# A change to a kernel

A Trainium2 kernel in raw Bass. Each change is traced through the code before it is run; then its result is given, and at the end why.

## The inputs

From the reference program:

~~~python
D_MODEL = 1024
BATCH = 1
SEQ = 256
DEPTH = 1
EPS = 1e-5
HYENA_WIDTH = D_MODEL // 2
SHORT_CONV = 3
FILTER_EMB_DIM = 17
FILTER_BANDS = (FILTER_EMB_DIM - 1) // 2
FILTER_HIDDEN = 64
DECAY_TARGET = 1e-2
FAST_DECAY_PCT = 0.3
SLOW_DECAY_PCT = 1.5
ATTN_HEADS = 4
ATTN_HEAD_DIM = 64
ATTN_V_DIM = 2 * ATTN_HEAD_DIM
ATTN_WIDTH = ATTN_HEADS * ATTN_V_DIM
Q_BLOCK = 128
N_BRANCHES = 2
IN_COLS = 3 * HYENA_WIDTH + 3 * ATTN_WIDTH + N_BRANCHES * D_MODEL
N_EXPERTS = 32
TOP_K = 4
D_EXPERT = D_MODEL
SWIGLU_LIMIT = 7.0
SWIGLU_ALPHA = 1.702
EXPERT_BLOCK = 256
kernel_name = "hybrid_hyena_diffattn_moe_adaln"
~~~

The reference program's inputs, by name, type and shape:

~~~text
x: float32 [1, 256, 1024]
c: float32 [1, 1024]
w_ada: float32 [1, 1024, 6144]
b_ada: float32 [1, 6144]
norm_mix_g: float32 [1, 1024]
w_in: float32 [1, 1024, 5120]
b_in: float32 [1, 5120]
hy_conv_w: float32 [1, 3, 1536]
hy_conv_b: float32 [1, 1536]
filt_w1: float32 [1, 17, 64]
filt_b1: float32 [1, 64]
filt_w2: float32 [1, 64, 64]
filt_b2: float32 [1, 64]
filt_w3: float32 [1, 64, 64]
filt_b3: float32 [1, 64]
filt_w4: float32 [1, 64, 1024]
filt_freq: float32 [1, 64]
hy_d_skip: float32 [1, 512]
lambda_qk: float32 [1, 4, 64]
attn_subln_g: float32 [1, 128]
w_hy_out: float32 [1, 512, 1024]
w_attn_out: float32 [1, 512, 1024]
w_mix_out: float32 [1, 1024, 1024]
norm_ffn_g: float32 [1, 1024]
w_router: float32 [1, 1024, 32]
b_router: float32 [1, 32]
w_gate_up: float32 [1, 32, 1024, 2048]
b_gate_up: float32 [1, 32, 2048]
w_down: float32 [1, 32, 1024, 1024]
b_down: float32 [1, 32, 1024]
final_norm_g: float32 [1024]
~~~

## The kernel

This version passes the check below. Parts that the changes do not touch are left out, as marked.

~~~python
import math
from contextlib import ExitStack
import concourse.bass as bass
from concourse import mybir
F32 = mybir.dt.float32
I32 = mybir.dt.int32
U32 = mybir.dt.uint32
ALU = mybir.AluOpType
ACT = mybir.ActivationFunctionType
AX = mybir.AxisListType
P = 128
D = 1024
L = 256
TT = L // P
KD = D // P
HW = 512
CT = HW // P
HEADS = 4
E = 32
TOPK = 4
FE = 1024
SLOTS = 64
ITEMS = 48
EXTRA = ITEMS - E
EPS = 1e-5
LAM_INIT = 0.2
SLOPES = [2.0 ** (-8.0 * (h + 1) / HEADS) for h in range(HEADS)]
TWO_PI = 2.0 * math.pi
TAB = {}
# ... lines 30 to 34 left out
TABW = _at
# ... lines 36 to 70 left out
def build(nc, a, out):
    with ExitStack() as ctx:
        regions = {}
        top = [0]
        def region(name, words):
            regions[name] = (top[0], words)
            top[0] += words
        for name, words in (
                ("ring", 24576), ("dft", 1024), ("inv", 1024), ("qm", 2048), ("ur", 12 * 258), ("uc", 3072),
                ("kf", 2560), ("x", 2048), ("adr", 1536), ("on", 512), ("xn", 2048), ("ht", 2048),
                ("kt", 1024), ("ve", 1024), ("sc", 1024), ("at", 512), ("ab", 512),
                ("g1b", 1024), ("g2b", 1024), ("gub", 1024),
                ("tab", TABW), ("prm", 128), ("prmT", 128), ("lam", 256), ("bv", 512), ("br", 32),
                ("cs", 256), ("mask", 128), ("modc", 48), ("tiny", 1040)):
            region(name, words)
        arena = ctx.enter_context(nc.sbuf_tensor("arena", [P, top[0]], F32))
        table_i = ctx.enter_context(nc.sbuf_tensor("table_i", [1, 64], I32))
        ps = ctx.enter_context(nc.psum_tensor("ps", [P, 8, 512], F32))
        def at(name, off=0, words=None):
            o, w = regions[name]
            words = w - off if words is None else words
            assert off + words <= w, name
            return arena[:, o + off:o + off + words]
        def tab(name):
            o, w = TAB[name]
            return at("tab", o, w)
        def span(name, off, words):
            o = regions[name][0] + off
            return arena[:, o:o + words]
# ... lines 100 to 102 left out
        NJ, NC = 4, 2
# ... lines 104 to 110 left out
        Y = at("ur", 0, 2048).rearrange("p (f c) -> p f c", f=4)
# ... lines 112 to 138 left out
        cs = at("cs").rearrange("p (k r) -> p k r", k=KD)
        wr = at("lam").rearrange("p (k e) -> p k e", k=KD)
        wr_scaled = at("cs").rearrange("p (k e) -> p k e", k=KD)
        modc = at("modc").rearrange("p (g q j) -> p g q j", g=3, q=4)
# ... lines 143 to 147 left out
        tiny_at = [0]
        def tiny(words):
            o = tiny_at[0]
            tiny_at[0] += words
            return at("tiny", o, words)
        ss, rs, ss4 = tiny(2), tiny(2), tiny(4)
# ... lines 154 to 166 left out
        M = tiny(64).rearrange("p (t e) -> p t e", t=TT)
        G = tiny(64).rearrange("p (t e) -> p t e", t=TT)
# ... lines 169 to 181 left out
        GT = oh_words
        hTp = at("ht", 0, 1024).rearrange("p (k s) -> p k s", k=KD)
        Sel = at("ht", 1024, 256).rearrange("p (t s) -> p t s", t=TT)
        Wt = at("ht", 1280, 256).rearrange("p (t s) -> p t s", t=TT)
        Wtmp = at("ht", 1536, 256).rearrange("p (t s) -> p t s", t=TT)
        Pw = at("ht", 1792, 256).rearrange("p (t q) -> p t q", t=TT)
        actT = tab("dist").rearrange("p (j s) -> p j s", j=4)
        u_sb, s_sb, g_sb = at("kf", 2024, 512), at("g1b", 0, 512), at("g1b", 512, 512)
        t_sb = act_o = u_sb
        mask = at("mask").rearrange("p (i s) -> p i s", i=2)
        fin = at("xn").rearrange("p (t d) -> p t d", t=TT)
        zT = at("sc", 0, 256)
        w1, w2, w3 = at("sc", 256, 64), at("sc", 320, 64), at("sc", 384, 64)
        hid = at("qm", 0, 256)
        ang, turns = at("kt", 0, 256), at("kt", 256, 256)
        C_C, C_BHY, C_BQ, C_BK, C_BG, C_W, C_CB, C_DS, C_SG, C_F = 0, 8, 20, 24, 28, 44, 80, 92, 96, 97
        def col(c, p0=0, p1=P):
            return prmT[p0:p1, c:c + 1]
        def sem(name):
            return ctx.enter_context(nc.semaphore(name))
        names = """tab_in x_in prm_in filt_in decay_in dft_in inv_in ada_in lam_in bv_in br_in wr_in gain_in
# ... lines 203 to 207 left out
            u_ps u_sb v_sb vT_rdy vt_ps vt_sb V_ps Y_rdy yT_ps yhy_rdy lam_a lam_e
            s_ps s_sb negm_rdy exp_done a_rdy aT_ps aT_sb o_ps o_sq on_rdy oT_ps oT_sb
            rb_ps rb_sb pj_ps pj_sb gat_rdy mix_ps x1_rdy x2_rdy x1_sq  x1T_ps bc_sb x1T_dve x1T_act exc_sb
            log_ps top_rdy top_exp m_rdy rank_ps cnt_ps cnt_sb ex_ps g_all gt_ps gt_sb tables sel0_rdy m01_rdy ga0_act ga0_dve
            consumed tr_done sc_done ga_done pt_done
            g_rdy sig_rdy act_rdy actT_rdy y_rdy ga_sb pt_sb sel_rdy wt_rdy mask_rdy
            sc_tile fin_sq fin_rdy dve_step act_step dve_loop pool_step""".split()
        S = {n: sem(n) for n in names}
        s_front = [sem(f"front_in{j}") for j in range(6)]
        s_slot = [sem(f"slot_in{k}") for k in range(11)]
        s_last = [sem(f"last_down_in{c}") for c in range(4)]
        pj_bank = (0, 1, 4, 5)
        class Steps:
            def __init__(self, eng, s, base=0):
                self.eng, self.s, self.base, self.n = eng, s, base, 0
            def __call__(self, ins):
                ins.then_inc(self.s, 1)
                self.n += 1
                self.eng.wait_ge(self.s, self.base + self.n)
            def start(self, ins):
                ins.then_inc(self.s, 1)
                self.n += 1
        def sig(eng, ins, name, value):
            ins.then_inc(S[name], 1)
            eng.wait_ge(S[name], value)
# ... lines 233 to 253 left out
        def block_view(b):
            kind = b[0]
            k = {"ada": 2, "in": 8, "hy": 4, "att": 4, "mix": 4}[kind]
            return ring[where[b] % 6].rearrange("p (k n) -> p k n", k=k)
        w_gu, w_dn = a["w_gate_up"], a["w_down"]
        in8, in9, hy, att, mix0, mix1 = (ring[where[b] % 6] for b in blocks[-6:])
        slots = [in8, span("dft", 0, 4096), in9, hy, att, span("ur", 4096, 4096), span("kt", 0, 4096), mix0, mix1,
                 span("ur", 0, 4096), span("x", 0, 4096)]
        NS = len(slots)
        A0, DA, B0, DB, PAIR = 0, NJ, NJ + NC, 2 * NJ + NC, 2 * (NJ + NC)
        FIXED = E // 2 - 1
        fixed_slot = [(PAIR * FIXED + i) % NS for i in range(DB)]
        uses_before = [sum(n % NS == k for n in range(PAIR * FIXED)) for k in range(NS)]
        def place(p, i):
            if isinstance(p, int):
                n = PAIR * p + i
                return slots[n % NS], s_slot[n % NS], 16 * (n // NS + 1)
            k = fixed_slot[i]
            return slots[k], s_slot[k], p * 16 + 16 * (uses_before[k] + 1 - FIXED)
        def piece(c):
            return slots[fixed_slot[DA + c // 2]][:, 2048 * (c % 2):2048 * (c % 2 + 1)]
        def used(p, i):
            return p * PAIR + i
        fgB = slots[fixed_slot[A0]][:, 0:D]
        junk = slots[fixed_slot[A0 + 1]][:, 0:2048]
        block = ctx.enter_context(nc.Block())
        @block.sync
        def _(sp):
            def wait_used(b):
                kind, i, j = b
                if kind == "ada":
# ... lines 285 to 302 left out
            for n, b in enumerate(blocks):
# ... lines 304 to 308 left out
                elif n == 2:
                    sp.dma_start(dft, a["t_dft"].rearrange("(t p) f -> p t f", p=P)).then_inc(S["dft_in"], 16)
            def gate_up(place_, expert, j):
                dst, landed, _ = place_
                src = w_gu[expert, j] if isinstance(expert, int) else w_gu[bass.ds(expert, 1), j]\
                    .rearrange("o p n -> p (o n)")
                sp.dma_start(dst, src).then_inc(landed, 16)
            def down(place_, expert, c):
                dst, landed, _ = place_
                src = w_dn[expert, c] if isinstance(expert, int) else w_dn[bass.ds(expert, 1), c]\
                    .rearrange("o p n -> p (o n)")
                sp.dma_start(dst, src).then_inc(landed, 16)
            wait_used(blocks[-6])
            gate_up(place(0, 0), 0, 0)
# ... lines 323 to 340 left out
            down(place(0, DB), 1, 0)
            def free(p, i):
                sp.wait_ge(S["consumed"], used(p, i - NS + 1))
            def pair_of(p, e_a, e_b):
                for j in range(NJ):
                    free(p, A0 + j)
                    gate_up(place(p, A0 + j), e_a, j)
                for c in range(NC):
                    if isinstance(p, int):
                        free(p, DA + c)
                    else:
                        sp.wait_ge(S["consumed"], used(p, c - 1))
                    down(place(p, DA + c), e_a, c)
                for j in range(NJ):
                    free(p, B0 + j)
                    gate_up(place(p, B0 + j), e_b, j)
                if isinstance(p, int):
                    for c in range(NC):
                        free(p, DB + c)
                        down(place(p, DB + c), e_b, c)
                else:
                    for c in range(4):
                        sp.wait_ge(S["consumed"], used(p, DA + c // 2 + 1))
                        sp.dma_start(piece(c), w_dn[bass.ds(e_b, 1), c // 2, :, 2048 * (c % 2):2048 * (c % 2 + 1)]
                                     .rearrange("o p n -> p (o n)")).then_inc(s_last[c], 16)
            def expert_of(index):
                return sp.value_load(table_i[0:1, bass.ds(index, 1)], min_val=0, max_val=E - 1)
            free(0, DB + 1)
            down(place(0, DB + 1), 1, 1)
            for p in range(1, FIXED):
                pair_of(p, 2 * p, 2 * p + 1)
            sp.wait_ge(S["tables"], 2)
            n_pairs = sp.value_load(table_i[0:1, 48:49], min_val=E // 2, max_val=ITEMS // 2)
            with sp.Fori(FIXED, n_pairs) as p:
                pair_of(p, expert_of(p * 2), expert_of(p * 2 + 1))
            q = sp.value_load(table_i[0:1, 49:50], min_val=E // 2 - 1, max_val=ITEMS // 2 - 1)
            sp.wait_ge(S["consumed"], used(q, DA))
            sp.dma_start(fgB, a["final_norm_g"][:].partition_broadcast(P)).then_inc(S["fg_in"], 16)
            for t in range(TT):
                for h in range(2):
                    sp.wait_ge(S["fin_rdy"], 2 * t + h + 1)
                    sp.dma_start(out[0, t * P:(t + 1) * P, 512 * h:512 * (h + 1)], fin[:, t, 512 * h:512 * (h + 1)])\
                        .then_inc(S["out_done"], 16)
            sp.wait_ge(S["out_done"], 16 * TT * 2)
        @block.gpsimd
        def _(pool):
            nc.gpsimd.memset(prm, 0.0).then_inc(S["prm_zero"], 1)
            pool.wait_ge(S["filt_sb"], TT)
            pool.wait_ge(S["kB_ps"], 2)
            nc.gpsimd.memset(uraw[:, :, 0:1], 0.0).then_inc(S["pad_zero"], 1)
            nc.gpsimd.memset(uraw[:, :, 257:258], 0.0).then_inc(S["pad_zero"], 1)
        @block.tensor
        def _(pe):
            mm = pe.matmul
            def bank(b, n=512, o=0):
                return ps[:, b, o:o + n]
            def front_in(b):
                n = where[b]
                pe.wait_ge(s_front[n % 6], 16 * (n // 6 + 1))
                return block_view(b)
# ... lines 401 to 403 left out
            pe.wait_ge(S["filt_in"], 16 * 5)
            mm(ps[0:64, 0, 0:256], w1[0:17, :], zT[0:17, :], start=True, stop=True).then_inc(S["f1_ps"], 1)
            pe.wait_ge(S["hid_1"], 1)
            mm(ps[0:64, 1, 0:256], w2[0:64, :], hid[0:64, :], start=True, stop=True).then_inc(S["f2_ps"], 1)
            pe.wait_ge(S["hid_2"], 1)
            mm(ps[0:64, 2, 0:256], w3[0:64, :], hid[0:64, :], start=True, stop=True).then_inc(S["f3_ps"], 1)
            def ada_first(b, js):
                for j in js:
# ... lines 412 to 425 left out
            def ada_cols(g, b):
                for j in range(4):
                    last = pe.transpose(bank(b, 128, j * 128), adr[g][:, j * P:(j + 1) * P], ident)
                return last
# ... lines 430 to 439 left out
            for s in range(2):
                for t in range(TT):
                    mm(bank(4 + 2 * s + t), hid[0:64, t * P:(t + 1) * P], w4[0:64, s * HW:(s + 1) * HW],
                       start=True, stop=True).then_inc(S["f4_ps"], 1)
            ada_first(3, (1,))
            pe.wait_ge(S["xn_rdy"], 1)
# ... lines 446 to 614 left out
            def mixed(t, c0, n, k):
                return mm(bank(7 if c0 == 768 else 2 * t + c0 // 512, n), merged[:, k, t * P:(t + 1) * P],
                          mix[k // 4][:, k % 4, c0:c0 + n], start=(k == 0), stop=(k == KD - 1), skip_group_check=True)
# ... lines 618 to 665 left out
            def add_x1(t, h):
                mm(bank(2 * t + h), ident, x1[:, t, h * 512:(h + 1) * 512], start=True, stop=False, skip_group_check=True)
# ... lines 668 to 677 left out
            pe.wait_ge(S["gub_in"], 32)
            pe.wait_ge(S["mask_rdy"], 1)
            biases(0)
            add_x1(1, 0)
# ... lines 682 to 698 left out
            def expert_sums():
                pe.wait_ge(S["cnt_sb"], 2)
                mm(bank(1, 48, 384), cntT2[0:E, :], tri[0:E, 0:48], start=True, stop=True).then_inc(S["ex_ps"], 1)
            def gather(p):
                pe.wait_ge(S["sel_rdy"], p + 1)
                for half in range(2):
                    b = 7 - half
                    if half and isinstance(p, int) and p == 1:
                        pe.wait_ge(S["gt_sb"], 1)
                    for kk in range(4):
                        k = 4 * half + kk
                        for t in range(TT):
                            last = mm(bank(b, 128, kk * 128), xn[:, t, k * P:(k + 1) * P], Sel[:, t, :],
                                      start=(t == 0), stop=(t == TT - 1))
                    last.then_inc(S["ga_done"], 1)
            def gate_up_block(p, s, j):
                w, landed, count = place(p, (B0 if s else A0) + j)
                pe.wait_ge(landed, count)
                for kk in range(2):
                    k = 2 * j + kk
                    for b in range(2):
                        for h in range(2):
                            o = kk * 2048 + b * 1024 + h * 512
                            last = mm(ps[64 * h:64 * h + 64, 4 + b, :], hTp[:, k, s * 64:(s + 1) * 64],
                                      w[:, o:o + 512], start=False, stop=(k == KD - 1))
                last.then_inc(S["consumed"], 1)
            def gate_up(p, s):
                biases(s)
                for j in range(NJ):
                    gate_up_block(p, s, j)
            def act_transpose():
                for j in range(4):
                    last = pe.transpose(bank(7, 128, j * 128), act_o[:, j * P:(j + 1) * P], ident)
                last.then_inc(S["tr_done"], 1)
            def down(pieces):
                n = KD // len(pieces)
                for c, (rows, landed, count) in enumerate(pieces):
                    pe.wait_ge(landed, count)
                    for qq in range(n):
                        q = n * c + qq
                        lhs = actT[:, q % 4, (q // 4) * 64:(q // 4) * 64 + 64]
                        for h in range(2):
                            last = mm(ps[64 * h:64 * h + 64, 6, :], lhs,
                                      rows[:, qq * D + h * 512:qq * D + (h + 1) * 512],
                                      start=(q == 0), stop=(q == 7))
                    if q % 4 == 3:
                        last.then_inc(S["consumed"], 1)
            def scatter(stop):
                for t in range(TT):
                    for h in range(2):
                        last = mm(bank(2 * t + h), Pw[:, t, :], y[:, h * 512:(h + 1) * 512],
                                  start=False, stop=stop, skip_group_check=True)
                    if stop and t < TT - 1:
                        last.then_inc(S["sc_tile"], 1)
                last.then_inc(S["sc_done"], 1)
            def place_weights():
                for t in range(TT):
                    last = pe.transpose(bank(7, 128, t * 128), Wt[:, t, :], ident)
                last.then_inc(S["pt_done"], 1)
            pe.wait_ge(S["sel0_rdy"], 1)
            gather0(0, 0)
            gather0(0, 1)
            pe.wait_ge(S["sel_rdy"], 1)
            gather0(1, 0).then_inc(S["ga_done"], 1)
            gather0(1, 1).then_inc(S["ga_done"], 1)
            for j in range(NJ):
                if j % 2:
# ... lines 766 to 769 left out
                if j < 2:
                    gather0(0, j + 2)
                    gather0(1, j + 2).then_inc(S["ga_done"], 1)
                if j == 0:
                    counts()
# ... lines 775 to 783 left out
            def down_bias():
                pe.wait_ge(S["gt_sb"], 1)
                pe.wait_ge(S["bd_sb"], 1)
                for t in range(TT):
                    for h in range(2):
                        mm(bank(2 * t + h), GT[64:64 + E, t * P:(t + 1) * P], b_down[64:64 + E, h * 512:(h + 1) * 512],
                           start=False, stop=False, skip_group_check=True)
            def down_a(p):
                pe.wait_ge(S["act_rdy"], p * 2 + 1)
                act_transpose()
                pe.wait_ge(S["actT_rdy"], p * 2 + 1)
                down([place(p, DA + c) for c in range(NC)])
            def gate_up_b(p):
                gate_up(p, 1)
                pe.wait_ge(S["y_rdy"], p * 2 + 1)
                if isinstance(p, int) and p == 0:
                    expert_weights_turned()
                gather(p + 1)
            def down_b(p):
                pe.wait_ge(S["ga_sb"], p * 2 + 1)
                pe.wait_ge(S["act_rdy"], p * 2 + 2)
                act_transpose()
                pe.wait_ge(S["actT_rdy"], p * 2 + 2)
                pe.wait_ge(S["wt_rdy"], p + 1)
                place_weights()
                pe.wait_ge(S["ga_sb"], p * 2 + 2)
                if isinstance(p, int):
                    down([place(p, DB + c) for c in range(NC)])
                else:
                    down([(piece(c), s_last[c], p * 16 + 16 * (1 - FIXED)) for c in range(4)])
            down_a(0)
            gate_up_b(0)
            down_b(0)
            def pair_of(p):
                pe.wait_ge(S["mask_rdy"], p + 1)
                gate_up(p, 0)
                pe.wait_ge(S["y_rdy"], p * 2)
                pe.wait_ge(S["pt_sb"], p)
                scatter(False)
                down_a(p)
                gate_up_b(p)
                down_b(p)
            for p in range(1, FIXED):
                pair_of(p)
            down_bias()
            pe.wait_ge(S["tables"], 2)
            n_pairs = pe.value_load(table_i[0:1, 48:49], min_val=E // 2, max_val=ITEMS // 2)
            with pe.Fori(FIXED, n_pairs) as p:
                pair_of(p)
            pe.wait_ge(S["y_rdy"], n_pairs * 2)
            pe.wait_ge(S["pt_sb"], n_pairs)
            scatter(True)
        @block.scalar
        def _(act):
            A = nc.scalar.activation
            step = Steps(act, S["act_step"])
            for dst, name in ((zT[0:17, :], a["t_z"]), (w1[0:17, :], a["filt_w1"][0]), (w2[0:64, :], a["filt_w2"][0]),
                              (w3[0:64, :], a["filt_w3"][0]), (w4[0:64, :], a["filt_w4"][0])):
                act.dma_start(dst, name).then_inc(S["filt_in"], 16)
            act.dma_start(x, a["x"][0].rearrange("(t p) d -> p t d", p=P)).then_inc(S["x_in"], 16)
            for q in range(4):
# ... lines 845 to 859 left out
            def sine(n):
                act.wait_ge(S[f"ang_{n}"], 1)
                A(hid[0:64, :], ang[0:64, :], ACT.Sin).then_inc(S[f"hid_{n}"], 1)
# ... lines 863 to 865 left out
            for t in range(TT):
                A(xn[:, t, :], x[:, t, :], ACT.Square, accum_out=ss[:, t:t + 1]).then_inc(S["x_sq"], 1)
            bias_rows(1)
            bias_rows(2)
# ... lines 870 to 950 left out
            def row_squares(t, h, ready):
# ... lines 952 to 954 left out
                A(squares, x1[:, t, 512 * h:512 * (h + 1)], ACT.Square,
                  accum_out=ss4[:, 2 * t + h:2 * t + h + 1]).then_inc(S["x1_sq"], 1)
            def columns_in(t, half):
                act.wait_ge(S["x1T_ps"], 1 + t + half * t)
                A(hT[:, 4 * half:4 * half + 4, t * P:(t + 1) * P],
                  ps[:, 5, :].rearrange("p (k t) -> p k t", k=4), ACT.Copy).then_inc(S["x1T_act"], 1)
            row_squares(0, 0, 1)
            row_squares(0, 1, 2)
# ... lines 963 to 966 left out
            for n in range(2):
                act.wait_ge(S["ga_done"], 2 * n + 1)
                for c in range(2):
                    k = 4 * n + c
                    last = A(hTp[:, k, :], ps[:, 7, (2 * n + c) * P:(2 * n + c + 1) * P], ACT.Identity, scale=gs2(k), bias=sh2(k))
                last.then_inc(S["ga0_act"], 1)
            act.wait_ge(S["top_rdy"], 1)
            A(gexp, gexp, ACT.Exp).then_inc(S["top_exp"], 1)
            def sigmoid(i):
                act.wait_ge(S["g_rdy"], i + 1)
                A(s_sb, g_sb, ACT.Sigmoid, scale=1.702).then_inc(S["sig_rdy"], 1)
            def act_copy(i):
                act.wait_ge(S["tr_done"], i + 1)
                A(actT.rearrange("p j s -> p (j s)"), ps[:, 7, :], ACT.Copy).then_inc(S["actT_rdy"], 1)
            def gathered_half(p, half):
                act.wait_ge(S["ga_done"], p * 2 + (half + 3))
                for kk in range(4):
                    k = 4 * half + kk
                    last = A(hTp[:, k, :], ps[:, 7 - half, kk * P:(kk + 1) * P], ACT.Identity,
                             scale=gs2(k), bias=sh2(k))
                last.then_inc(S["ga_sb"], 1)
            def gathered(p):
                for half in range(2):
                    gathered_half(p, half)
            def pair_of(p):
                sigmoid(p * 2)
                act_copy(p * 2)
                sigmoid(p * 2 + 1)
                if isinstance(p, int) and p == 0:
                    act.wait_ge(S["gt_ps"], 1)
                    A(GT[64:64 + E, :], ps[0:E, 6, 0:256], ACT.Copy).then_inc(S["gt_sb"], 1)
                gathered(p + 1)
                act_copy(p * 2 + 1)
            pair_of(0)
            act.wait_ge(S["tables"], 2)
            n_pairs = act.value_load(table_i[0:1, 48:49], min_val=E // 2, max_val=ITEMS // 2)
            with act.Fori(1, n_pairs) as p:
                pair_of(p)
            for t in range(TT):
                if t < TT - 1:
                    act.wait_ge(S["sc_tile"], t + 1)
                else:
                    act.wait_ge(S["sc_done"], n_pairs)
                for h in range(2):
                    A(junk[:, 512 * (2 * t + h):512 * (2 * t + h + 1)], ps[:, 2 * t + h, :], ACT.Square,
                      accum_out=ss4[:, 2 * t + h:2 * t + h + 1]).then_inc(S["fin_sq"], 1)
        @block.vector
        def _(v):
            V = nc.vector
            step = Steps(v, S["dve_step"])
            def rstd1(dst, src, n, done=None):
                m, t = nwt[:, 0:1], nwt[:, 4:5]
                step(V.tensor_scalar(m, src, -0.5 / n, -0.5 * EPS, ALU.mult, ALU.add))
                step(V.tensor_scalar(dst.bitcast(I32), m.bitcast(I32), -0.5, float(0x5F3759DF - 1077936128), ALU.mult, ALU.add))
                for n in range(3):
                    step(V.scalar_tensor_tensor(t, dst, m, dst, ALU.mult, ALU.mult))
                    last = V.scalar_tensor_tensor(dst, t, 1.5, dst, ALU.add, ALU.mult)
                    if n < 2 or done is None:
                        step(last)
                if done is not None:
                    last.then_inc(done, 1)
            def rstd_start(dst, src, n):
                w = dst.shape[1]
                m = nwt[:, 0:w]
                step(V.tensor_scalar(m, src, 1.0 / n, EPS, ALU.mult, ALU.add))
                step(V.tensor_scalar(dst.bitcast(I32), m.bitcast(I32), -0.5, float(0x5F3759DF), ALU.mult, ALU.add))
            def rstd_round(dst, done=None):
                w = dst.shape[1]
                m, t = nwt[:, 0:w], nwt[:, 4:4 + w]
# ... lines 1036 to 1040 left out
                else:
                    last.then_inc(done, 1)
            def rstd(dst, src, n, done=None):
                rstd_start(dst, src, n)
                rstd_round(dst)
                rstd_round(dst)
                rstd_round(dst, done)
# ... lines 1048 to 1065 left out
            step(V.tensor_tensor(cb, at("cs", 0, 8), prmT[:, C_C:C_C + 8], ALU.mult))
# ... lines 1067 to 1194 left out
            def head_squares(t):
                v.wait_ge(S["o_sq"], t + 1)
                step(V.tensor_reduce(oss, at("bv").rearrange("p (h e) -> p h e", h=HEADS), AX.X, ALU.add))
# ... lines 1198 to 1252 left out
            def rows_of(p):
                src = ohI[:, bass.ds(p * 2, 2)] if not isinstance(p, int) else ohI[:, 2 * p:2 * p + 2]
                V.tensor_copy(mask, src.unsqueeze(2).to_broadcast([P, 2, SLOTS])).then_inc(S["mask_rdy"], 1)
# ... lines 1256 to 1313 left out
            columns_gathered(0)
            def blocks_beyond(dst, cnt, tmp, signal=None):
                step(V.tensor_scalar(dst, cnt, 64.0, None, ALU.is_gt))
                for n, edge in enumerate((128.0, 192.0)):
# ... lines 1318 to 1325 left out
            def positions():
# ... lines 1327 to 1336 left out
                step(V.tensor_reduce(pk, pos_k, AX.X, ALU.add))
            def activate(i, done, st):
                v.wait_ge(S["consumed"], done)
                sig(v, V.tensor_scalar(g_sb, ps[:, 4, :], 7.0, None, ALU.min), "g_rdy", i + 1)
                st(V.tensor_scalar(u_sb, ps[:, 5, :], 7.0, -7.0, ALU.min, ALU.max))
                st(V.scalar_tensor_tensor(t_sb, u_sb, 1.0, g_sb, ALU.add, ALU.mult))
                v.wait_ge(S["sig_rdy"], i + 1)
                V.tensor_tensor(act_o, t_sb, s_sb, ALU.mult).then_inc(S["act_rdy"], 1)
            def select(st):
                for k in range(TOPK):
                    for t in range(TT):
                        s = pk[:, k, t:t + 1]
                        if k == 0:
                            ins = V.tensor_scalar(Sel[:, t, :], iota, s, None, ALU.is_equal)
                        else:
                            ins = V.scalar_tensor_tensor(Sel[:, t, :], iota, s, Sel[:, t, :], ALU.is_equal, ALU.add)
                        st(ins)
                for t in range(TT):
                    ins = V.tensor_scalar(Sel[:, t, :], Sel[:, t, :], rs[:, t:t + 1], None, ALU.mult)
                    if t == TT - 1:
                        ins.then_inc(S["sel_rdy"], 1)
                    else:
                        st(ins)
            def weigh(st):
                for k in range(TOPK):
                    for t in range(TT):
                        dst = Wt if k == 0 else Wtmp
                        st(V.tensor_scalar(dst[:, t, :], iota, pk[:, k, t:t + 1], gk[:, k, t:t + 1],
                                           ALU.is_equal, ALU.mult))
                    if k == TOPK - 1:
                        V.tensor_tensor(Wt, Wt, Wtmp, ALU.add).then_inc(S["wt_rdy"], 1)
                    elif k:
                        st(V.tensor_tensor(Wt, Wt, Wtmp, ALU.add))
            def advance(st):
                st(V.tensor_scalar(pk, pk, -128.0, None, ALU.add))
            def y_copy(done, s):
                v.wait_ge(S["consumed"], done)
                for h in range(2):
                    last = V.tensor_tensor(y[64 * s:64 * s + 64, 512 * h:512 * (h + 1)], ps[64 * h:64 * h + 64, 6, :],
                                           gate2B[64 * h:64 * h + 64, 512 * h:512 * (h + 1)], ALU.mult)
                last.then_inc(S["y_rdy"], 1)
            def placed(p):
                v.wait_ge(S["pt_done"], p + 1)
                V.tensor_copy(Pw.rearrange("p t q -> p (t q)"), ps[:, 7, 0:256]).then_inc(S["pt_sb"], 1)
            v.wait_ge(S["ex_ps"], 1)
            sig(v, V.tensor_copy(exc, ps[:, 1, 384:432]), "exc_sb", 1)
            positions()
# ... lines 1384 to 1389 left out
            def expert_weights():
                for k in range(TOPK):
                    g2 = gk[:, k, :].unsqueeze(2).to_broadcast([P, TT, E])
                    if k == 0:
                        sig(v, V.tensor_tensor(G, oh[:, 0, :, :], g2, ALU.mult), "g_all", 1)
                    else:
                        step(V.tensor_tensor(wrk, oh[:, k, :, :], g2, ALU.mult))
                        sig(v, V.tensor_tensor(G, G, wrk, ALU.add), "g_all", k + 1)
            def item_tables():
                step(V.tensor_tensor(cmpI, inc.unsqueeze(1).to_broadcast([P, EXTRA, E]),
                                     tab("item")[:, 0:EXTRA].unsqueeze(2).to_broadcast([P, EXTRA, E]), ALU.is_le))
                step(V.tensor_reduce(ef[:, E:ITEMS], cmpI, AX.X, ALU.add))
                step(V.tensor_scalar(ef[:, E:ITEMS], ef[:, E:ITEMS], float(E - 1), None, ALU.min))
                step(V.memset(ohI[:, ITEMS:ITEMS + 2], 0.0))
                step(V.tensor_scalar(ohI[:, E:ITEMS], ef[:, E:ITEMS], lane, None, ALU.is_equal))
                step(V.tensor_scalar(tmpe[:, 0:8], tab("odd"), exc[:, 40:41], None, ALU.is_le))
                step(V.tensor_reduce(pairs_f[:, 0:1], tmpe[:, 0:8], AX.X, ALU.add))
                step(V.tensor_scalar(pairs_f[:, 0:1], pairs_f[:, 0:1], float(E // 2), None, ALU.add))
                sig(v, V.tensor_copy(table_i[0:1, 0:ITEMS], ef[0:1, :]), "tables", 1)
                for n in range(1, 3):
                    step(V.tensor_scalar(pairs_f[:, n:n + 1], pairs_f[:, 0:1], -float(n), None, ALU.add))
                sig(v, V.tensor_copy(table_i[0:1, 48:51], pairs_f[0:1, 0:3]), "tables", 2)
            def down_bias_scaled():
                v.wait_ge(S["bc_sb"], 4)
                v.wait_ge(S["bd_in"], 16)
                sig(v, V.tensor_tensor(b_down[64:64 + E, :], b_down[64:64 + E, :], gate2B[64:64 + E, :], ALU.mult), "bd_sb", 1)
            def pair_of(p, st):
                if isinstance(p, int):
                    activate(0, used(0, DA), st)
                else:
                    y_copy(used(p, 0), 1)
                    activate(p * 2, used(p, DA), st)
                    v.wait_ge(S["pt_done"], p)
                weigh(st)
                v.wait_ge(S["wt_rdy"], p + 1)
                advance(st)
                v.wait_ge(S["ga_done"], p * 2 + 4)
                select(st)
                if not isinstance(p, int):
                    v.wait_ge(S["sc_done"], p)
                y_copy(used(p, B0), 0)
                if isinstance(p, int):
                    expert_weights()
                    item_tables()
                activate(p * 2 + 1, used(p, DB), st)
                rows_of(p + 1)
                placed(p)
            pair_of(0, step)
            down_bias_scaled()
            v.wait_ge(S["tables"], 2)
            n_pairs = v.value_load(table_i[0:1, 48:49], min_val=E // 2, max_val=ITEMS // 2)
            PER = 2 * 2 + (TOPK * TT + TOPK - 2) + 1 + (TOPK * TT + 1)
            with v.Fori(1, n_pairs) as p:
                st = Steps(v, S["dve_loop"], p * PER - PER)
                pair_of(p, st)
                assert st.n == PER, (st.n, PER)
            y_copy(used(n_pairs, 0), 1)
            v.wait_ge(S["fg_in"], 16)
            for t in range(TT):
                v.wait_ge(S["fin_sq"], 2 * t + 2)
                step(V.tensor_tensor(ss[:, t:t + 1], ss4[:, 2 * t:2 * t + 1], ss4[:, 2 * t + 1:2 * t + 2], ALU.add))
                rstd1(rs[:, t:t + 1], ss[:, t:t + 1], D)
                for h in range(2):
                    V.scalar_tensor_tensor(fin[:, t, 512 * h:512 * (h + 1)], ps[:, 2 * t + h, :], rs[:, t:t + 1],
                                           fgB[:, 512 * h:512 * (h + 1)], ALU.mult, ALU.mult).then_inc(S["fin_rdy"], 1)
def kernel(**inputs):
    import numpy as np
    import concourse.bacc as bacc
    from concourse.bass_utils import run_bass_kernel_spmd
    nc = bacc.Bacc("TRN2", target_bir_lowering=False, num_devices=1, dynamic_dma_scratch_size=1024)
    arrays, aps = {}, {}
    for name, value in list(inputs.items()) + list(host_tables().items()):
        v = np.asarray(value)
        if name == "w_gate_up":
            v = v[0].reshape(E, 4, 2, P, 2 * FE).transpose(0, 1, 3, 2, 4).reshape(E, 4, P, 4 * FE)
        elif name == "w_down":
            v = v[0].reshape(E, 2, 4, P, D).transpose(0, 1, 3, 2, 4).reshape(E, 2, P, 4 * D)
        v = np.ascontiguousarray(v)
        arrays["in_" + name] = v
        aps[name] = nc.dram_tensor("in_" + name, v.shape, mybir.dt.from_np(v.dtype), kind="ExternalInput").ap()
    out = nc.dram_tensor("out_0", (1, L, D), F32, kind="ExternalOutput").ap()
    build(nc, aps, out)
    r = run_bass_kernel_spmd(nc, [arrays], core_ids=[0])
    return r.results[0]["out_0"]
~~~

## The check

Each version is built for the chip and then run in the instruction-level simulator with its race detector on. The run must end, and the outputs must be finite and agree with the reference within bounds. A version can fail by a data race, a semaphore race, a deadlock, NaN or inf, wrong values, a read of memory that it has not written, or a refusal by the build. The simulator fills memory that was never written with NaN and refuses most reads of bytes that still belong to an earlier tile.

## Change 1, to the kernel above

~~~diff
--- before.py
+++ after.py
@@ -81,7 +81,7 @@
                 ("kt", 1024), ("ve", 1024), ("sc", 1024), ("at", 512), ("ab", 512),
                 ("g1b", 1024), ("g2b", 1024), ("gub", 1024),
                 ("tab", TABW), ("prm", 128), ("prmT", 128), ("lam", 256), ("bv", 512), ("br", 32),
-                ("cs", 256), ("mask", 128), ("modc", 48), ("tiny", 1040)):
+                ("cs", 256), ("mask", 128), ("actT2", 512), ("modc", 48), ("tiny", 1040)):
             region(name, words)
         arena = ctx.enter_context(nc.sbuf_tensor("arena", [P, top[0]], F32))
         table_i = ctx.enter_context(nc.sbuf_tensor("table_i", [1, 64], I32))
@@ -186,6 +186,7 @@
         Wtmp = at("ht", 1536, 256).rearrange("p (t s) -> p t s", t=TT)
         Pw = at("ht", 1792, 256).rearrange("p (t q) -> p t q", t=TT)
         actT = tab("dist").rearrange("p (j s) -> p j s", j=4)
+        actT2 = at("actT2").rearrange("p (j s) -> p j s", j=4)
         u_sb, s_sb, g_sb = at("kf", 2024, 512), at("g1b", 0, 512), at("g1b", 512, 512)
         t_sb = act_o = u_sb
         mask = at("mask").rearrange("p (i s) -> p i s", i=2)
@@ -211,7 +212,7 @@
             log_ps top_rdy top_exp m_rdy rank_ps cnt_ps cnt_sb ex_ps g_all gt_ps gt_sb tables sel0_rdy m01_rdy ga0_act ga0_dve
             consumed tr_done sc_done ga_done pt_done
             g_rdy sig_rdy act_rdy actT_rdy y_rdy ga_sb pt_sb sel_rdy wt_rdy mask_rdy
-            sc_tile fin_sq fin_rdy dve_step act_step dve_loop pool_step""".split()
+            sc_part fin_sq fin_rs fin_act fin_rdy loop_y dve_step act_step dve_loop pool_step""".split()
         S = {n: sem(n) for n in names}
         s_front = [sem(f"front_in{j}") for j in range(6)]
         s_slot = [sem(f"slot_in{k}") for k in range(11)]
@@ -262,7 +263,8 @@
         NS = len(slots)
         A0, DA, B0, DB, PAIR = 0, NJ, NJ + NC, 2 * NJ + NC, 2 * (NJ + NC)
         FIXED = E // 2 - 1
-        fixed_slot = [(PAIR * FIXED + i) % NS for i in range(DB)]
+        L_B, L_DA, L_DB = NJ, 2 * NJ, 2 * NJ + NC
+        fixed_slot = [(PAIR * FIXED + i) % NS for i in range(NS)]
         uses_before = [sum(n % NS == k for n in range(PAIR * FIXED)) for k in range(NS)]
         def place(p, i):
             if isinstance(p, int):
@@ -271,11 +273,11 @@
             k = fixed_slot[i]
             return slots[k], s_slot[k], p * 16 + 16 * (uses_before[k] + 1 - FIXED)
         def piece(c):
-            return slots[fixed_slot[DA + c // 2]][:, 2048 * (c % 2):2048 * (c % 2 + 1)]
+            return slots[fixed_slot[0 if c // 2 else L_DB]][:, 2048 * (c % 2):2048 * (c % 2 + 1)]
         def used(p, i):
             return p * PAIR + i
-        fgB = slots[fixed_slot[A0]][:, 0:D]
-        junk = slots[fixed_slot[A0 + 1]][:, 0:2048]
+        fgB = slots[fixed_slot[1]][:, 0:D]
+        junk = slots[fixed_slot[2]][:, 0:2048]
         block = ctx.enter_context(nc.Block())
         @block.sync
         def _(sp):
@@ -346,23 +348,30 @@
                     free(p, A0 + j)
                     gate_up(place(p, A0 + j), e_a, j)
                 for c in range(NC):
-                    if isinstance(p, int):
-                        free(p, DA + c)
-                    else:
-                        sp.wait_ge(S["consumed"], used(p, c - 1))
+                    free(p, DA + c)
                     down(place(p, DA + c), e_a, c)
                 for j in range(NJ):
                     free(p, B0 + j)
                     gate_up(place(p, B0 + j), e_b, j)
-                if isinstance(p, int):
-                    for c in range(NC):
-                        free(p, DB + c)
-                        down(place(p, DB + c), e_b, c)
-                else:
-                    for c in range(4):
-                        sp.wait_ge(S["consumed"], used(p, DA + c // 2 + 1))
-                        sp.dma_start(piece(c), w_dn[bass.ds(e_b, 1), c // 2, :, 2048 * (c % 2):2048 * (c % 2 + 1)]
-                                     .rearrange("o p n -> p (o n)")).then_inc(s_last[c], 16)
+                for c in range(NC):
+                    free(p, DB + c)
+                    down(place(p, DB + c), e_b, c)
+            def looped_pair(p, e_a, e_b):
+                sp.wait_ge(S["loop_y"], p)
+                for j in range(NJ):
+                    free(p, j)
+                    gate_up(place(p, j), e_a, j)
+                for j in range(NJ):
+                    free(p, L_B + j)
+                    gate_up(place(p, L_B + j), e_b, j)
+                for c in range(NC):
+                    free(p, L_DA + c)
+                    down(place(p, L_DA + c), e_a, c)
+                for c in range(4):
+                    if c % 2 == 0:
+                        free(p, L_DB + c // 2)
+                    sp.dma_start(piece(c), w_dn[bass.ds(e_b, 1), c // 2, :, 2048 * (c % 2):2048 * (c % 2 + 1)]
+                                 .rearrange("o p n -> p (o n)")).then_inc(s_last[c], 16)
             def expert_of(index):
                 return sp.value_load(table_i[0:1, bass.ds(index, 1)], min_val=0, max_val=E - 1)
             free(0, DB + 1)
@@ -372,15 +381,21 @@
             sp.wait_ge(S["tables"], 2)
             n_pairs = sp.value_load(table_i[0:1, 48:49], min_val=E // 2, max_val=ITEMS // 2)
             with sp.Fori(FIXED, n_pairs) as p:
-                pair_of(p, expert_of(p * 2), expert_of(p * 2 + 1))
+                looped_pair(p, expert_of(p * 2), expert_of(p * 2 + 1))
             q = sp.value_load(table_i[0:1, 49:50], min_val=E // 2 - 1, max_val=ITEMS // 2 - 1)
-            sp.wait_ge(S["consumed"], used(q, DA))
+            sp.wait_ge(S["consumed"], used(q, NJ))
             sp.dma_start(fgB, a["final_norm_g"][:].partition_broadcast(P)).then_inc(S["fg_in"], 16)
-            for t in range(TT):
-                for h in range(2):
-                    sp.wait_ge(S["fin_rdy"], 2 * t + h + 1)
-                    sp.dma_start(out[0, t * P:(t + 1) * P, 512 * h:512 * (h + 1)], fin[:, t, 512 * h:512 * (h + 1)])\
-                        .then_inc(S["out_done"], 16)
+            def store(t, h):
+                sp.dma_start(out[0, t * P:(t + 1) * P, 512 * h:512 * (h + 1)], fin[:, t, 512 * h:512 * (h + 1)])\
+                    .then_inc(S["out_done"], 16)
+            sp.wait_ge(S["fin_act"], 1)
+            store(0, 0)
+            sp.wait_ge(S["fin_rdy"], 1)
+            store(1, 1)
+            sp.wait_ge(S["fin_act"], 2)
+            store(0, 1)
+            sp.wait_ge(S["fin_rdy"], 2)
+            store(1, 0)
             sp.wait_ge(S["out_done"], 16 * TT * 2)
         @block.gpsimd
         def _(pool):
@@ -712,7 +727,7 @@
                                       start=(t == 0), stop=(t == TT - 1))
                     last.then_inc(S["ga_done"], 1)
             def gate_up_block(p, s, j):
-                w, landed, count = place(p, (B0 if s else A0) + j)
+                w, landed, count = place(p, (A0, B0 if isinstance(p, int) else L_B)[s] + j)
                 pe.wait_ge(landed, count)
                 for kk in range(2):
                     k = 2 * j + kk
@@ -730,26 +745,26 @@
                 for j in range(4):
                     last = pe.transpose(bank(7, 128, j * 128), act_o[:, j * P:(j + 1) * P], ident)
                 last.then_inc(S["tr_done"], 1)
-            def down(pieces):
+            def down(pieces, act=actT, out_bank=6):
                 n = KD // len(pieces)
                 for c, (rows, landed, count) in enumerate(pieces):
                     pe.wait_ge(landed, count)
                     for qq in range(n):
                         q = n * c + qq
-                        lhs = actT[:, q % 4, (q // 4) * 64:(q // 4) * 64 + 64]
+                        lhs = act[:, q % 4, (q // 4) * 64:(q // 4) * 64 + 64]
                         for h in range(2):
-                            last = mm(ps[64 * h:64 * h + 64, 6, :], lhs,
+                            last = mm(ps[64 * h:64 * h + 64, out_bank, :], lhs,
                                       rows[:, qq * D + h * 512:qq * D + (h + 1) * 512],
                                       start=(q == 0), stop=(q == 7))
                     if q % 4 == 3:
                         last.then_inc(S["consumed"], 1)
-            def scatter(stop):
+            def scattered(t, h, stop):
+                return mm(bank(2 * t + h), Pw[:, t, :], y[:, h * 512:(h + 1) * 512],
+                          start=False, stop=stop, skip_group_check=True)
+            def scatter():
                 for t in range(TT):
                     for h in range(2):
-                        last = mm(bank(2 * t + h), Pw[:, t, :], y[:, h * 512:(h + 1) * 512],
-                                  start=False, stop=stop, skip_group_check=True)
-                    if stop and t < TT - 1:
-                        last.then_inc(S["sc_tile"], 1)
+                        last = scattered(t, h, False)
                 last.then_inc(S["sc_done"], 1)
             def place_weights():
                 for t in range(TT):
@@ -807,10 +822,7 @@
                 pe.wait_ge(S["wt_rdy"], p + 1)
                 place_weights()
                 pe.wait_ge(S["ga_sb"], p * 2 + 2)
-                if isinstance(p, int):
-                    down([place(p, DB + c) for c in range(NC)])
-                else:
-                    down([(piece(c), s_last[c], p * 16 + 16 * (1 - FIXED)) for c in range(4)])
+                down([place(p, DB + c) for c in range(NC)])
             down_a(0)
             gate_up_b(0)
             down_b(0)
@@ -819,20 +831,43 @@
                 gate_up(p, 0)
                 pe.wait_ge(S["y_rdy"], p * 2)
                 pe.wait_ge(S["pt_sb"], p)
-                scatter(False)
+                scatter()
                 down_a(p)
                 gate_up_b(p)
                 down_b(p)
             for p in range(1, FIXED):
                 pair_of(p)
             down_bias()
+            def looped_pair(p):
+                pe.wait_ge(S["mask_rdy"], p + 1)
+                pe.wait_ge(S["y_rdy"], p * 2)
+                gate_up(p, 0)
+                pe.wait_ge(S["pt_sb"], p)
+                scatter()
+                pe.wait_ge(S["act_rdy"], p * 2 + 1)
+                act_transpose()
+                gate_up(p, 1)
+                pe.wait_ge(S["actT_rdy"], p * 2 + 1)
+                gather(p + 1)
+                pe.wait_ge(S["act_rdy"], p * 2 + 2)
+                pe.wait_ge(S["ga_sb"], p * 2 + 1)
+                act_transpose()
+                down([place(p, L_DA + c) for c in range(NC)], actT, 4)
+                pe.wait_ge(S["actT_rdy"], p * 2 + 2)
+                pe.wait_ge(S["wt_rdy"], p + 1)
+                place_weights()
+                pe.wait_ge(S["ga_sb"], p * 2 + 2)
+                down([(piece(c), s_last[c], p * 16 + 16 * (1 - FIXED)) for c in range(4)], actT2, 5)
             pe.wait_ge(S["tables"], 2)
             n_pairs = pe.value_load(table_i[0:1, 48:49], min_val=E // 2, max_val=ITEMS // 2)
             with pe.Fori(FIXED, n_pairs) as p:
-                pair_of(p)
+                looped_pair(p)
+            pe.wait_ge(S["pt_sb"], n_pairs)
+            pe.wait_ge(S["loop_y"], n_pairs)
+            scattered(0, 0, True).then_inc(S["sc_part"], 1)
             pe.wait_ge(S["y_rdy"], n_pairs * 2)
-            pe.wait_ge(S["pt_sb"], n_pairs)
-            scatter(True)
+            for t, h in ((0, 1), (1, 0), (1, 1)):
+                scattered(t, h, True).then_inc(S["sc_part"], 1)
         @block.scalar
         def _(act):
             A = nc.scalar.activation
@@ -975,9 +1010,9 @@
             def sigmoid(i):
                 act.wait_ge(S["g_rdy"], i + 1)
                 A(s_sb, g_sb, ACT.Sigmoid, scale=1.702).then_inc(S["sig_rdy"], 1)
-            def act_copy(i):
+            def act_copy(i, dst=actT):
                 act.wait_ge(S["tr_done"], i + 1)
-                A(actT.rearrange("p j s -> p (j s)"), ps[:, 7, :], ACT.Copy).then_inc(S["actT_rdy"], 1)
+                A(dst.rearrange("p j s -> p (j s)"), ps[:, 7, :], ACT.Copy).then_inc(S["actT_rdy"], 1)
             def gathered_half(p, half):
                 act.wait_ge(S["ga_done"], p * 2 + (half + 3))
                 for kk in range(4):
@@ -997,19 +1032,28 @@
                     A(GT[64:64 + E, :], ps[0:E, 6, 0:256], ACT.Copy).then_inc(S["gt_sb"], 1)
                 gathered(p + 1)
                 act_copy(p * 2 + 1)
+            def looped_pair(p):
+                sigmoid(p * 2)
+                act_copy(p * 2)
+                sigmoid(p * 2 + 1)
+                gathered(p + 1)
+                act_copy(p * 2 + 1, actT2)
             pair_of(0)
+            with act.Fori(1, FIXED) as p:
+                pair_of(p)
             act.wait_ge(S["tables"], 2)
             n_pairs = act.value_load(table_i[0:1, 48:49], min_val=E // 2, max_val=ITEMS // 2)
-            with act.Fori(1, n_pairs) as p:
-                pair_of(p)
+            with act.Fori(FIXED, n_pairs) as p:
+                looped_pair(p)
             for t in range(TT):
-                if t < TT - 1:
-                    act.wait_ge(S["sc_tile"], t + 1)
-                else:
-                    act.wait_ge(S["sc_done"], n_pairs)
                 for h in range(2):
+                    act.wait_ge(S["sc_part"], 2 * t + h + 1)
                     A(junk[:, 512 * (2 * t + h):512 * (2 * t + h + 1)], ps[:, 2 * t + h, :], ACT.Square,
                       accum_out=ss4[:, 2 * t + h:2 * t + h + 1]).then_inc(S["fin_sq"], 1)
+            act.wait_ge(S["fin_rs"], 1)
+            for h in range(2):
+                A(fin[:, 0, 512 * h:512 * (h + 1)], fin[:, 0, 512 * h:512 * (h + 1)], ACT.Copy, scale=rs[:, 0:1])\
+                    .then_inc(S["fin_act"], 1)
         @block.vector
         def _(v):
             V = nc.vector
@@ -1369,11 +1413,13 @@
                         st(V.tensor_tensor(Wt, Wt, Wtmp, ALU.add))
             def advance(st):
                 st(V.tensor_scalar(pk, pk, -128.0, None, ALU.add))
-            def y_copy(done, s):
+            def y_copy(done, s, out_bank=6, first_half=None):
                 v.wait_ge(S["consumed"], done)
                 for h in range(2):
-                    last = V.tensor_tensor(y[64 * s:64 * s + 64, 512 * h:512 * (h + 1)], ps[64 * h:64 * h + 64, 6, :],
+                    last = V.tensor_tensor(y[64 * s:64 * s + 64, 512 * h:512 * (h + 1)], ps[64 * h:64 * h + 64, out_bank, :],
                                            gate2B[64 * h:64 * h + 64, 512 * h:512 * (h + 1)], ALU.mult)
+                    if h == 0 and first_half:
+                        last.then_inc(S[first_half], 1)
                 last.then_inc(S["y_rdy"], 1)
             def placed(p):
                 v.wait_ge(S["pt_done"], p + 1)
@@ -1417,7 +1463,7 @@
                 if isinstance(p, int):
                     activate(0, used(0, DA), st)
                 else:
-                    y_copy(used(p, 0), 1)
+                    y_copy(used(p, 0), 1, 6, "loop_y")
                     activate(p * 2, used(p, DA), st)
                     v.wait_ge(S["pt_done"], p)
                 weigh(st)
@@ -1427,31 +1473,57 @@
                 select(st)
                 if not isinstance(p, int):
                     v.wait_ge(S["sc_done"], p)
-                y_copy(used(p, B0), 0)
+                y_copy(used(p, B0), 0, 6, "loop_y" if isinstance(p, int) else None)
                 if isinstance(p, int):
                     expert_weights()
                     item_tables()
                 activate(p * 2 + 1, used(p, DB), st)
                 rows_of(p + 1)
                 placed(p)
+            def looped_pair(p, st):
+                activate(p * 2, used(p, NJ), st)
+                v.wait_ge(S["pt_done"], p)
+                weigh(st)
+                v.wait_ge(S["wt_rdy"], p + 1)
+                advance(st)
+                v.wait_ge(S["ga_done"], p * 2 + 4)
+                select(st)
+                activate(p * 2 + 1, used(p, L_DA), st)
+                rows_of(p + 1)
+                v.wait_ge(S["sc_done"], p)
+                y_copy(used(p, L_DB), 0, 4)
+                placed(p)
+                y_copy(used(p, PAIR), 1, 5, "loop_y")
             pair_of(0, step)
             down_bias_scaled()
-            v.wait_ge(S["tables"], 2)
-            n_pairs = v.value_load(table_i[0:1, 48:49], min_val=E // 2, max_val=ITEMS // 2)
             PER = 2 * 2 + (TOPK * TT + TOPK - 2) + 1 + (TOPK * TT + 1)
-            with v.Fori(1, n_pairs) as p:
+            with v.Fori(1, FIXED) as p:
                 st = Steps(v, S["dve_loop"], p * PER - PER)
                 pair_of(p, st)
                 assert st.n == PER, (st.n, PER)
-            y_copy(used(n_pairs, 0), 1)
+            y_copy(used(FIXED, 0), 1)
+            v.wait_ge(S["tables"], 2)
+            n_pairs = v.value_load(table_i[0:1, 48:49], min_val=E // 2, max_val=ITEMS // 2)
+            with v.Fori(FIXED, n_pairs) as p:
+                st = Steps(v, S["dve_loop"], p * PER - PER)
+                looped_pair(p, st)
+                assert st.n == PER, (st.n, PER)
             v.wait_ge(S["fg_in"], 16)
-            for t in range(TT):
-                v.wait_ge(S["fin_sq"], 2 * t + 2)
-                step(V.tensor_tensor(ss[:, t:t + 1], ss4[:, 2 * t:2 * t + 1], ss4[:, 2 * t + 1:2 * t + 2], ALU.add))
-                rstd1(rs[:, t:t + 1], ss[:, t:t + 1], D)
-                for h in range(2):
-                    V.scalar_tensor_tensor(fin[:, t, 512 * h:512 * (h + 1)], ps[:, 2 * t + h, :], rs[:, t:t + 1],
-                                           fgB[:, 512 * h:512 * (h + 1)], ALU.mult, ALU.mult).then_inc(S["fin_rdy"], 1)
+            def scaled_by_g(t, h):
+                v.wait_ge(S["fin_sq"], 2 * t + h + 1)
+                step(V.tensor_tensor(fin[:, t, 512 * h:512 * (h + 1)], ps[:, 2 * t + h, :], fgB[:, 512 * h:512 * (h + 1)],
+                                     ALU.mult))
+            scaled_by_g(0, 0)
+            scaled_by_g(0, 1)
+            scaled_by_g(1, 0)
+            v.wait_ge(S["fin_sq"], 4)
+            halves = ss4.rearrange("p (t h) -> p t h", t=TT)
+            step(V.tensor_tensor(ss, halves[:, :, 0], halves[:, :, 1], ALU.add))
+            rstd(rs, ss, D, S["fin_rs"])
+            v.wait_ge(S["fin_rs"], 1)
+            V.scalar_tensor_tensor(fin[:, 1, 512:1024], ps[:, 3, :], rs[:, 1:2], fgB[:, 512:1024], ALU.mult, ALU.mult)\
+                .then_inc(S["fin_rdy"], 1)
+            V.tensor_scalar(fin[:, 1, 0:512], fin[:, 1, 0:512], rs[:, 1:2], None, ALU.mult).then_inc(S["fin_rdy"], 1)
 def kernel(**inputs):
     import numpy as np
     import concourse.bacc as bacc
~~~

### Trace

1. Hunks in order.
   - A region `actT2` (512 words) joins the arena, with a view.
   - `sc_tile` goes; `sc_part`, `fin_rs`, `fin_act` and `loop_y` come.
   - `fixed_slot` grows to 11 entries; `piece`, `fgB` and `junk` change slots.
   - SP: a `looped_pair` with the order A, B, down A, pieces; new stores.
   - PE: `down` takes an operand and bank; `scatter` splits; a `looped_pair` puts down results in banks 4 and 5.
   - ACT: two loops, `actT2` as second copy target, final scaling.
   - DVE: `y_copy` takes a bank and a half signal; two loops; a new tail.

2. Slots. NJ=4, NC=2, PAIR=12, NS=11, FIXED=15, and 180 % 11 = 4, so `fixed_slot` is 4,5,6,7,8,9,10,0,1,2,3. Looped A uses slots 4–7, B uses 8,9,10,0, down A uses 1,2. Pieces 0,1 use slot 3 and pieces 2,3 use slot 4 again. PE's `consumed` order in a trip is A 1–4, B 5–8, down A 9–10, down B 11–12, matching `used(p, NJ)`, `used(p, L_DA)`, `used(p, L_DB)` and `used(p, PAIR)`.

3. Does `free` guard each refill? It waits for 12p+i-10. At p=15, i=0 this is 170, and block 169, the last user of slot 4, makes 170. At p=16, i=1 it is 183, while the previous use ended at 182. Slot 4 is different at p=16: pieces 2,3 end at 192, but `free(16,0)` asks only for 182. The preceding `sp.wait_ge(S["loop_y"], p)` must cover it.

4. `loop_y` counts one in pair 0 and one in each of pairs 1–14, giving 15. `y_copy(used(FIXED, 0), 1)` adds none, and pair 15 brings 16 from the first half of `y_copy(used(p, PAIR), 1, 5, "loop_y")`, which itself waits for 192. So SP at p=16 starts after all pieces were read, and at p=15 its 15 is available early in DVE's pair 14. Inside a trip, pieces 2,3 wait `free(p, 11)` = 12p+1, the read of A block 0. The slot reuse is closed by those two waits.

5. Landing counts. At p=15 `place` asks 16*(uses_before+1), the next fill of that slot; `s_last` asks 240-224 = 16, its first fill. Each semaphore gets one fill per trip, and each refill waits for the previous consumer, so no two fills share a count.

6. Banks 4 and 5. A bias write at the top of a trip follows `y_rdy` ≥ 2p: pair 14 leaves 29, the extra `y_copy` makes 30, matching p=15. In later trips it covers both down results. `gate_up(p, 1)` follows `act_rdy` ≥ 2p+1, after DVE read A's banks. Down A writes bank 4 after `act_rdy` ≥ 2p+2, by which point activation B has read 4 and 5; down B in bank 5 comes later. The body of `biases` is left out; its start flags are taken as unchanged.

7. Banks 6 and 7. `act_transpose` A follows `pt_sb` ≥ p, so Pw's copy has left bank 7. `gather(p + 1)` follows `actT_rdy` ≥ 2p+1. Bank 6 is free at p=15 by `y_rdy` 30 and later by the previous trip's `ga_sb` ≥ 2p. Transpose B follows `ga_sb` ≥ 2p+1, and `place_weights` follows `actT_rdy` ≥ 2p+2. DVE's bank 7 read in `placed` runs beside PE's bank 5, a different bank, so the PSUM collision rule of the Trainium skill (two engines in one bank and quadrant) is respected.

8. Operands. `actT2` is completely written by `act_copy(p * 2 + 1, actT2)` before the piece matmuls. `actT` is still held for down A while B's transpose is copied, and the next write follows PE's later `tr_done`. Activation B overwrites `u_sb` after consumed 12p+8, which follows transpose A on PE, whose matmuls complete in program order per the Trainium skill's TensorE page. `mask` is rewritten after the same point, when both biases have run. `y` and Pw are rewritten after `sc_done` ≥ p, and PE's p-th scatter gives p.

9. Can the trip deadlock? At p=15 DVE activates at 184, then needs `pt_done` 15, present after pair 14, and `ga_done` 34: 4 from the initial gathers plus 2 for each of 15 pairs, present. Then `sel_rdy` becomes 17, which `gather(16)` wants. Activation B needs 188, already issued by PE before that gather. ACT runs sigmoid, copy, sigmoid, `gathered(16)`, copy, the order in which PE supplies `tr_done` 31, `ga_done` 35 and 36, `tr_done` 32. DVE then takes 190, `pt_done` 16, 192, as PE issues them. SP never waits on anything later in the trip than 12p+1. No cycle forms.

10. DVE steps. Two activations give 4, `weigh` 8+2, `advance` 1, `select` 8+1: 24 = PER. Trips 1–14 leave 336, and p=15 has base 15*24-24 = 336. The counters join.

11. End. `scattered(0, 0, True)` waits `pt_sb` and `loop_y` at n_pairs. It reads `y[:, 0:512]`; rows 0–63 were written before `placed`, rows 64–127 by the signalled half. The other half writes columns 512–1023. The remaining three follow `y_rdy` 2n. `sc_part` order 00,01,10,11 matches ACT's 2t+h+1; each `fin_sq` then frees the bank for DVE, so ACT and DVE do not share a bank.

12. `fgB` is slot 5, loaded after `used(q, NJ)`, when A is consumed; `junk` is slot 6, written after `sc_part`; piece data is in 3 and 4. `fin` overlays `xn`, whose last gather precedes `sc_part`. `ss` gets [P,2] from strided views of `ss4` after `fin_sq` 4. `rstd` signals `fin_rs`; most of `rstd_round` is left out, but its `last.then_inc(done, 1)` is printed. ACT scales row tile 0 after `fin_rs`, reading DVE data written earlier; DVE scales tile 1. SP's waits pair with (0,0),(1,1),(0,1),(1,0) and each producer has already written that half. `out_done` reaches 64. A Copy with a [P,1] scale is an ordinary ACTIVATE operand form: the ScalarE page of the Trainium skill gives scale as an immediate or a per-partition pointer.

13. Space. The printed regions without TABW now sum to 55800 words, 223200 bytes. `table_i` and a 1 KiB scratch leave about 1224 words of 224 KiB for TABW, whose definition is left out. `dist` takes 512; the others seen are small. The total cannot be formed, and this remains an uncertainty.

14. Weighing. No ordering fault was found. The riskiest access is the refill of slot 4 at the next trip, whose `free` is too weak by itself; `sp.wait_ge(S["loop_y"], p)` closes it. The remaining doubt is the unseen table width. The forecast is that the version passes.

Verdict before the run: it passes the check (chance of passing: 82 in 100).

### Result

The version passed the check. It also gave the right result on a Trainium2 chip.

## Why change 1 passed

A near version failed with a data race:

~~~text
PsumBankConflict: PSUM bank conflict (core 0): Activation READ(ps) and the earlier DVE READ(ps) both use PSUM bank 0, partitions 0-31, and nothing orders them: the earlier instruction is DVE instruction #935 and engine Activation is only synchronized with DVE instructions through #933.
Prior Instruction I-5564 : DVE TensorTensor wait:S[sc_part]>=1 out=[dt.float32@arena_set+41496:[[56914, 128], [1, 512]]] in=[dt.float32@ps_set:[[4096, 128], [1, 512]], dt.float32@arena_set+32768:[[56914, 128], [1, 512]]] op=AluOpType.mult  update:S[dve_step]++1
[cut]
~~~

From that version to this one (the hunks that bear on the fault; 6 others are left out):

~~~diff
--- before.py
+++ after.py
@@ -1504,18 +1510,19 @@
                 assert st.n == PER, (st.n, PER)
             v.wait_ge(S["fg_in"], 16)
-            def scaled_by_g(h):
-                v.wait_ge(S["sc_part"], h + 1)
-                step(V.tensor_tensor(fin[:, 0, 512 * h:512 * (h + 1)], ps[:, h, :], fgB[:, 512 * h:512 * (h + 1)], ALU.mult))
-            def final_rstd(t, done=None):
-                v.wait_ge(S["fin_sq"], 2 * t + 2)
-                step(V.tensor_tensor(ss[:, t:t + 1], ss4[:, 2 * t:2 * t + 1], ss4[:, 2 * t + 1:2 * t + 2], ALU.add))
-                rstd1(rs[:, t:t + 1], ss[:, t:t + 1], D, done)
-            scaled_by_g(0)
-            scaled_by_g(1)
-            final_rstd(0, S["fin_rs"])
-            final_rstd(1)
-            for h in range(2):
-                V.scalar_tensor_tensor(fin[:, 1, 512 * h:512 * (h + 1)], ps[:, 2 + h, :], rs[:, 1:2],
-                                       fgB[:, 512 * h:512 * (h + 1)], ALU.mult, ALU.mult).then_inc(S["fin_rdy"], 1)
+            def scaled_by_g(t, h):
+                v.wait_ge(S["fin_sq"], 2 * t + h + 1)
+                step(V.tensor_tensor(fin[:, t, 512 * h:512 * (h + 1)], ps[:, 2 * t + h, :], fgB[:, 512 * h:512 * (h + 1)],
+                                     ALU.mult))
+            scaled_by_g(0, 0)
+            scaled_by_g(0, 1)
+            scaled_by_g(1, 0)
+            v.wait_ge(S["fin_sq"], 4)
+            halves = ss4.rearrange("p (t h) -> p t h", t=TT)
+            step(V.tensor_tensor(ss, halves[:, :, 0], halves[:, :, 1], ALU.add))
+            rstd(rs, ss, D, S["fin_rs"])
+            v.wait_ge(S["fin_rs"], 1)
+            V.scalar_tensor_tensor(fin[:, 1, 512:1024], ps[:, 3, :], rs[:, 1:2], fgB[:, 512:1024], ALU.mult, ALU.mult)\
+                .then_inc(S["fin_rdy"], 1)
+            V.tensor_scalar(fin[:, 1, 0:512], fin[:, 1, 0:512], rs[:, 1:2], None, ALU.mult).then_inc(S["fin_rdy"], 1)
 def kernel(**inputs):
     import numpy as np
~~~

The easiest place to break is the tail, where ScalarE and VectorE both read PSUM banks 0 to 3. ScalarE runs `A(junk[...], ps[:, 2 * t + h, :], ACT.Square, ...)` after `sc_part`. VectorE multiplies the same bank by `fgB`.

In the near version `scaled_by_g(h)` opened with `v.wait_ge(S["sc_part"], h + 1)`. PE's increment therefore released both readers of bank 0 at once. The message prints the earlier party: DVE #935, a TensorTensor with `wait:S[sc_part]>=1`, output at 41496 (the start of `xn`, so `fin`) and second input at 32768 (slot 5, so `fgB`). The Activation instruction is not printed; it is likely the first Square.

The passing version opens with `v.wait_ge(S["fin_sq"], 2 * t + h + 1)`. Each Square increments `fin_sq` in the order 00, 01, 10, 11, so VectorE enters a bank only after ScalarE has finished with it. Bank 3 is read after `fin_sq` reaches 4.

The rule, from the message and the PSUM page of the Trainium skill: two engines may not access one bank in the same quadrant unordered, even when both only read. That page measured such a pair on trn2 raising `PSUM_COLLISION` with wrong data; the near version on a chip is not run.

The trace in hindsight. The forecast was right. Step 11 decided it: "each `fin_sq` then frees the bank for DVE, so ACT and DVE do not share a bank". Step 14 ranked the refill of slot 4 as the riskiest access; that one is real and closed, but the near run broke at the tail.

Step 13's doubt is settled: the build accepted the size. The near message prints a row of 56914 words, which less 55800 likely leaves 1114 for TABW, below the 1224 found. Steps 6 and 8 leaned on the left-out `biases`, and step 12 on the left-out part of `rstd_round`; the passing runs fit those readings without showing the lines.

To carry over. When a change lets VectorE and ScalarE both read a PSUM bank after a matmul, check that one reader waits on the other's completion; a shared wait on the producer's semaphore orders neither against the other.
